# A change to a kernel

A Trainium2 kernel in Tile. Each change is traced through the code before it is run; then its result is given, and at the end why.

## The inputs

From the reference program:

~~~python
D_MODEL = 1024
BATCH = 1
SEQ = 1024
DEPTH = 1
CHUNK = 64
EPS = 1e-6
N_MOD = 6
D_HGRN = 512
D_S5 = 256
D_LRU = 256
D_MIX = D_HGRN + D_S5 + D_LRU
HGRN_HEADS = 4
HGRN_DK = D_HGRN // HGRN_HEADS
S5_GROUP = 16
S5_GROUPS = D_S5 // S5_GROUP
S5_STATE = 64
S5_DT_MIN = 0.001
S5_DT_MAX = 0.1
LRU_BLOCKS = 4
LRU_BLOCK = D_LRU // LRU_BLOCKS
CONV_W = 4
LRU_C = 8.0
PEER_HEADS = 8
N_KEYS = 128
N_EXPERTS = N_KEYS * N_KEYS
PEER_DQ = 256
PEER_TOPK = 16
PEER_BLOCK = 128
IN_COLS = 4 * D_HGRN + D_S5 + 2 * D_LRU
IN_SPLITS = (D_HGRN, 2 * D_HGRN, 3 * D_HGRN, 4 * D_HGRN, 4 * D_HGRN + D_S5, 4 * D_HGRN + D_S5 + D_LRU)
kernel_name = 'hybrid_hgrn2_s5_rglru_peer_adaln'
~~~

The reference program's inputs, by name, type and shape:

~~~text
x: float32 [1, 1024, 1024]
c: float32 [1, 1024]
w_mod: float32 [1, 1024, 6144]
b_mod: float32 [1, 6144]
g_mix: float32 [1, 1024]
w_in: float32 [1, 1024, 2816]
hgrn_lb_logits: float32 [1, 512]
s5_a_re: float32 [1, 16, 64]
s5_a_im: float32 [1, 16, 64]
s5_b_re: float32 [1, 16, 64, 16]
s5_b_im: float32 [1, 16, 64, 16]
s5_c_re: float32 [1, 16, 16, 64]
s5_c_im: float32 [1, 16, 16, 64]
s5_log_dt: float32 [1, 16]
s5_d: float32 [1, 256]
s5_w_glu: float32 [1, 256, 256]
s5_b_glu: float32 [1, 256]
lru_conv_w: float32 [1, 4, 256]
lru_conv_b: float32 [1, 256]
lru_w_a: float32 [1, 4, 64, 64]
lru_b_a: float32 [1, 256]
lru_w_x: float32 [1, 4, 64, 64]
lru_b_x: float32 [1, 256]
lru_lambda: float32 [1, 256]
g_branch: float32 [1, 1024]
w_out: float32 [1, 1024, 1024]
g_ffn: float32 [1, 1024]
peer_w_q: float32 [1, 1024, 2048]
peer_sub_keys: float32 [1, 2, 128, 128]
peer_u: float32 [1, 16384, 1024]
peer_v: float32 [1, 16384, 1024]
g_final: float32 [1024]
~~~

## The kernel

This version passes the check below.

~~~python
from contextlib import ExitStack
import math
import concourse.bass as bass
import concourse.tile as tile
from concourse import mybir
from concourse._compat import with_exitstack
from concourse.masks import make_identity
F32 = mybir.dt.float32
I32 = mybir.dt.int32
U32 = mybir.dt.uint32
U8 = mybir.dt.uint8
AF = mybir.ActivationFunctionType
OP = mybir.AluOpType
AX = mybir.AxisListType
SEQ = 1024
DM = 1024
KT = DM // 128
EPS = 1e-6
TB = 256
NB = SEQ // TB
NT = TB // 128
NH = 4
HP = 8
TOPK = 16
NK = 128
CANDS = [(a, TOPK // (a + 1)) for a in range(TOPK)]
NCAND = sum(n for _, n in CANDS)
NEG = -3.0e38
COL_Q, COL_F, COL_I, COL_G, COL_U, COL_X, COL_Z = 0, 512, 1024, 1536, 2048, 2304, 2560
VECS = [("c", 8), ("b_mod", 48), ("g_mix", 8), ("g_branch", 8), ("g_ffn", 8), ("hgrn_lb_logits", 4),
        ("s5_d", 2), ("s5_b_glu", 2), ("lru_conv_b", 2), ("lru_b_a", 2), ("lru_b_x", 2),
        ("lru_lambda", 2), ("lru_conv_w", 8), ("s5_a_re", 8), ("s5_a_im", 8)]
@with_exitstack
def trunk(ctx, tc, x, c, w_mod, b_mod, g_mix, w_in, hgrn_lb_logits, s5_a_re, s5_a_im, s5_b_re, s5_b_im,
          s5_c_re, s5_c_im, s5_log_dt, s5_d, s5_w_glu, s5_b_glu, lru_conv_w, lru_conv_b,
          lru_w_a, lru_b_a, lru_w_x, lru_b_x, lru_lambda, g_branch, w_out, g_ffn,
          peer_w_q, peer_sub_keys, peer_u, peer_v, g_final, out):
    nc = tc.nc
    V, S, G, P_, D = nc.vector, nc.scalar, nc.gpsimd, nc.tensor, nc.sync
    src = {"c": c, "b_mod": b_mod, "g_mix": g_mix, "g_branch": g_branch, "g_ffn": g_ffn,
           "hgrn_lb_logits": hgrn_lb_logits, "s5_d": s5_d, "s5_b_glu": s5_b_glu, "lru_conv_b": lru_conv_b,
           "lru_b_a": lru_b_a, "lru_b_x": lru_b_x, "lru_lambda": lru_lambda, "lru_conv_w": lru_conv_w,
           "s5_a_re": s5_a_re, "s5_a_im": s5_a_im}
    x, w_mod, w_in, w_out, w_q = x[0], w_mod[0], w_in[0], w_out[0], peer_w_q[0]
    u_tab, v_tab, out = peer_u[0], peer_v[0], out[0]
    const = ctx.enter_context(tc.tile_pool(name="const", bufs=1))
    wp = ctx.enter_context(tc.tile_pool(name="wp", bufs=4))
    xp = ctx.enter_context(tc.tile_pool(name="xp", bufs=2))
    hp_ = ctx.enter_context(tc.tile_pool(name="hp", bufs=1))
    pp = ctx.enter_context(tc.tile_pool(name="pp", bufs=1))
    t4 = ctx.enter_context(tc.tile_pool(name="t4", bufs=3))
    t2 = ctx.enter_context(tc.tile_pool(name="t2", bufs=6))
    sm = ctx.enter_context(tc.tile_pool(name="sm", bufs=2))
    up = ctx.enter_context(tc.tile_pool(name="up", bufs=4))
    vp = ctx.enter_context(tc.tile_pool(name="vp", bufs=2))
    ps = ctx.enter_context(tc.tile_pool(name="ps", bufs=4, space=bass.MemoryType.PSUM))
    ph = ctx.enter_context(tc.tile_pool(name="ph", bufs=2, space=bass.MemoryType.PSUM))
    pa = ctx.enter_context(tc.tile_pool(name="pa", bufs=1, space=bass.MemoryType.PSUM))
    def bank():
        return ps.tile([128, 512], F32, name="bank")
    def T4():
        return t4.tile([128, 1024], F32, name="t4")
    def T2():
        return t2.tile([128, 512], F32, name="t2")
    def mm(o, l, r, st, sp):
        P_.matmul(o, l, r, start=st, stop=sp)
    ident = const.tile([128, 128], F32, name="ident")
    make_identity(nc, ident)
    ones = const.tile([128, 128], F32, name="ones")
    V.memset(ones, 1.0)
    epsc = const.tile([128, 1], F32, name="epsc")
    V.memset(epsc, EPS)
    rows = T2()[:, 0:128]
    V.memset(rows, 0.0)
    col = {}
    r0 = 0
    for nm, n in VECS:
        ap = src[nm]
        if nm == "lru_conv_w":
            ap = ap[0].rearrange("w (k p) -> (w k) p", p=128)
        elif nm in ("s5_a_re", "s5_a_im"):
            ap = ap[0].rearrange("(k two) s -> k (two s)", two=2)
        else:
            ap = ap.rearrange("o (k p) -> (o k) p", p=128)
        S.dma_start(out=rows[r0:r0 + n], in_=ap)
        col[nm] = r0
        r0 += n
    cols = const.tile([128, 128], F32, name="cols")
    b0 = bank()
    P_.transpose(b0[:, 0:128], rows, ident)
    V.tensor_copy(cols, b0[:, 0:128])
    def cv(nm, i=0, n=None):
        a = col[nm] + i
        return cols[:, a:a + (1 if n is None else n)]
    cond = const.tile([128, KT], F32, name="cond")
    S.activation(cond, cv("c", 0, 8), AF.Silu)
    mod = const.tile([128, 48], F32, name="mod")
    def load_w(w, c0):
        t = wp.tile([128, KT, 128], F32, name="w")
        D.dma_start(out=t, in_=w[:, c0:c0 + 128].rearrange("(k p) n -> p k n", p=128))
        return t
    def load_w2(w, k0, c0):
        t = wp.tile([128, 2, 512], F32, name="w")
        D.dma_start(out=t, in_=w[k0 * 128:(k0 + 2) * 128, c0:c0 + 512].rearrange("(k p) n -> p k n", p=128))
        return t
    def mod_cols(a, n):
        pm = bank()
        for i in range(n):
            w = load_w(w_mod, (a + i) * 128)
            for k in range(KT):
                mm(pm[:, i:i + 1], w[:, k], cond[:, k:k + 1], k == 0, k == KT - 1)
        V.tensor_tensor(mod[:, a:a + n], pm[:, 0:n], cv("b_mod", a, n), OP.add)
    mod_cols(0, 16)
    gmod = const.tile([128, KT], F32, name="gmod")
    V.scalar_tensor_tensor(gmod, mod[:, 8:16], 1.0, cv("g_mix", 0, 8), op0=OP.add, op1=OP.mult)
    def load_x(t):
        xt = xp.tile([128, DM], F32, name="xt")
        D.dma_start(out=xt, in_=x[t * 128:(t + 1) * 128])
        return xt
    def rstd_rows(ss, n):
        r = sm.tile([128, 1], F32, name="rs", bufs=4)
        S.activation(r, ss, AF.Sqrt, bias=epsc, scale=1.0 / n)
        r2 = sm.tile([128, 1], F32, name="rs2", bufs=4)
        V.reciprocal(r2, r)
        return r2
    def sumsq(xt):
        scr = sm.tile([128, DM], mybir.dt.bfloat16, name="scs", bufs=1)
        ss = sm.tile([128, 1], F32, name="ss", bufs=4)
        S.activation(scr, xt, AF.Square, accum_out=ss)
        return ss
    it_ = t2.tile([128, 512], I32, name="t2")[:, 0:128]
    G.iota(it_, [[1, 128]], base=0, channel_multiplier=0)
    is_ = t2.tile([128, 512], I32, name="t2")[:, 0:128]
    G.iota(is_, [[0, 128]], base=0, channel_multiplier=1)
    xr_ = t2.tile([128, 512], I32, name="t2")[:, 0:128]
    V.tensor_tensor(xr_, it_, is_, OP.bitwise_xor)
    xf = T2()[:, 0:128]
    V.tensor_copy(xf, xr_)
    sf = T2()[:, 0:128]
    V.tensor_tensor(sf, it_, is_, OP.is_ge)
    xm = T2()[:, 0:128]
    V.scalar_tensor_tensor(xm, xf, 1.0, sf, op0=OP.add, op1=OP.mult)
    masks = const.tile([128, 8, 128], U8, name="masks")
    lo, hi = T2()[:, 0:128], None
    V.tensor_single_scalar(masks[:, 0], xm, 1.0, OP.is_equal)
    for m in range(7):
        b = 1 << m
        V.tensor_single_scalar(lo, xm, float(b + 1), OP.is_ge)
        V.scalar_tensor_tensor(masks[:, m + 1], xm, float(2 * b + 1), lo, op0=OP.is_lt, op1=OP.mult)
    lbt = const.tile([128, 4, 4], F32, name="lbt")
    lg = cv("hgrn_lb_logits", 0, 4)
    V.tensor_tensor(lbt[:, 0], lg, lg, OP.subtract)
    S.activation(lbt[:, 1], lbt[:, 0], AF.Exp)
    V.reciprocal(lbt[:, 2], lbt[:, 1])
    V.tensor_tensor(lbt[:, 3], lbt[:, 1], lbt[:, 2], OP.mult)
    lb = const.tile([128, 4], F32, name="lb")
    V.tensor_tensor(lb, lbt[:, 3], lbt[:, 3], OP.subtract)
    lb1 = const.tile([128, 4], F32, name="lb1")
    V.tensor_scalar(lb1, lb, -1.0, 1.0, op0=OP.mult, op1=OP.add)
    bd = const.tile([128, 4, 128], F32, name="bd")
    V.memset(bd, 0.0)
    for q in range(2):
        for e in range(2):
            S.dma_start(out=bd[64 * e:64 * e + 64, q, 64 * e:64 * e + 64], in_=lru_w_a[0, 2 * q + e])
            S.dma_start(out=bd[64 * e:64 * e + 64, 2 + q, 64 * e:64 * e + 64], in_=lru_w_x[0, 2 * q + e])
    sp = const.tile([128, 8, 2], F32, name="sp")
    lam = cv("lru_lambda", 0, 2)
    S.activation(sp[:, 0], lam, AF.Abs)
    S.activation(sp[:, 1], sp[:, 0], AF.Exp, scale=-1.0)
    V.tensor_scalar(sp[:, 2], sp[:, 1], 1.0, None, op0=OP.add)
    S.activation(sp[:, 3], sp[:, 2], AF.Ln)
    V.tensor_scalar(sp[:, 4], sp[:, 2], -1.0, 1e-30, op0=OP.add, op1=OP.max)
    V.reciprocal(sp[:, 5], sp[:, 4])
    V.tensor_tensor(sp[:, 5], sp[:, 5], sp[:, 3], OP.mult)
    V.tensor_tensor(sp[:, 5], sp[:, 5], sp[:, 1], OP.mult)
    V.tensor_single_scalar(sp[:, 6], sp[:, 2], 1.0, OP.is_equal)
    V.tensor_tensor(sp[:, 6], sp[:, 6], sp[:, 1], OP.mult)
    V.tensor_tensor(sp[:, 5], sp[:, 5], sp[:, 6], OP.add)
    V.tensor_scalar(sp[:, 7], lam, -1.0, 0.0, op0=OP.mult, op1=OP.max)
    V.tensor_tensor(sp[:, 7], sp[:, 7], sp[:, 5], OP.add)
    spp = const.tile([128, 2], F32, name="spp")
    spn = const.tile([128, 2], F32, name="spn")
    V.tensor_scalar(spp, sp[:, 7], 8.0, None, op0=OP.mult)
    V.tensor_scalar(spn, sp[:, 7], -8.0, None, op0=OP.mult)
    CW = [6.28125, 0.0019350051879882812, 3.0199159819567e-07]
    MAGIC = 12582912.0
    PI = 3.1415925
    def reduce_angle(a, n, tmp):
        V.tensor_scalar(tmp, a, 1.0 / (2.0 * math.pi), MAGIC, op0=OP.mult, op1=OP.add)
        V.tensor_scalar(tmp, tmp, MAGIC, None, op0=OP.subtract)
        for k in CW:
            V.scalar_tensor_tensor(a, tmp, -k, a, op0=OP.mult, op1=OP.add)
        V.tensor_scalar(a, a, PI, -PI, op0=OP.min, op1=OP.max)
    halfpi = const.tile([128, 1], F32, name="halfpi")
    V.memset(halfpi, math.pi / 2)
    def sincos(s_out, c_out, a, tmp):
        S.activation(s_out, a, AF.Sin)
        S.activation(tmp, a, AF.Abs)
        S.activation(c_out, tmp, AF.Sin, bias=halfpi, scale=-1.0)
    ld = const.tile([8, 2], F32, name="ld")
    S.dma_start(out=ld, in_=s5_log_dt.rearrange("o (k two) -> (o k) two", two=2))
    ldx = T2()[0:8, 0:128].rearrange("p (a b) -> p a b", a=2)
    V.tensor_copy(ldx, ld.unsqueeze(2).to_broadcast([8, 2, 64]))
    b1 = bank()
    P_.transpose(b1[:, 0:8], ldx.rearrange("k a b -> k (a b)"), ident[0:8, 0:8])
    z5 = const.tile([128, 16, 8], F32, name="z5")
    dtc, lre, lim, mag, th, sn, cs, tq, abr, abi, den, nr, zr_, zi_, ta, tb_ = [z5[:, i] for i in range(16)]
    S.activation(dtc, b1[:, 0:8], AF.Exp)
    V.tensor_single_scalar(lre, cv("s5_a_re", 0, 8), -1e-4, OP.min)
    V.tensor_copy(lim, cv("s5_a_im", 0, 8))
    V.tensor_tensor(mag, lre, dtc, OP.mult)
    S.activation(mag, mag, AF.Exp)
    V.tensor_tensor(th, lim, dtc, OP.mult)
    reduce_angle(th, 8, tq)
    sincos(sn, cs, th, tq)
    V.tensor_tensor(abr, mag, cs, OP.mult)
    V.tensor_tensor(abi, mag, sn, OP.mult)
    V.tensor_tensor(den, lre, lre, OP.mult)
    V.tensor_tensor(ta, lim, lim, OP.mult)
    V.tensor_tensor(den, den, ta, OP.add)
    V.reciprocal(den, den)
    V.tensor_scalar(nr, abr, 1.0, None, op0=OP.subtract)
    V.tensor_tensor(zr_, nr, lre, OP.mult)
    V.tensor_tensor(ta, abi, lim, OP.mult)
    V.tensor_tensor(zr_, zr_, ta, OP.add)
    V.tensor_tensor(zr_, zr_, den, OP.mult)
    V.tensor_tensor(zi_, abi, lre, OP.mult)
    V.tensor_tensor(ta, nr, lim, OP.mult)
    V.tensor_tensor(zi_, zi_, ta, OP.subtract)
    V.tensor_tensor(zi_, zi_, den, OP.mult)
    bre = T2()[:, 0:128].rearrange("p (k c) -> p k c", c=16)
    bim = T2()[:, 0:128].rearrange("p (k c) -> p k c", c=16)
    for t, a in ((bre, s5_b_re), (bim, s5_b_im)):
        S.dma_start(out=t, in_=a[0].rearrange("(k two) s c -> (two s) k c", two=2))
    bT = const.tile([128, 2, 8, 128], F32, name="bT")
    G.memset(bT, 0.0)
    zrb = zr_.unsqueeze(2).to_broadcast([128, 8, 16])
    zib = zi_.unsqueeze(2).to_broadcast([128, 8, 16])
    for ri in range(2):
        t1 = T2()[:, 0:128].rearrange("p (k c) -> p k c", c=16)
        t2_ = T2()[:, 0:128].rearrange("p (k c) -> p k c", c=16)
        V.tensor_tensor(t1, bre if ri == 0 else bim, zrb, OP.mult)
        V.tensor_tensor(t2_, bim if ri == 0 else bre, zib, OP.mult)
        bx = T2()[:, 0:256].rearrange("p (k e c) -> p k e c", e=2, c=16)
        V.memset(bx, 0.0)
        for e in range(2):
            pr = slice(64 * e, 64 * e + 64)
            V.tensor_tensor(bx[pr, :, e, :], t1[pr], t2_[pr], OP.subtract if ri == 0 else OP.add)
        bxf = bx.rearrange("p k e c -> p (k e c)")
        bb = bank()
        for q in range(2):
            P_.transpose(bb[:, q * 128:q * 128 + 128], bxf[:, q * 128:q * 128 + 128], ident)
        for k in range(8):
            pr = slice(32 * (k % 4), 32 * (k % 4) + 32)
            V.tensor_copy(bT[pr, ri, k], bb[pr, (k // 4) * 128:(k // 4) * 128 + 128])
    cT = const.tile([128, 2, 2, 128], F32, name="cT")
    for ri, a in ((0, s5_c_re), (1, s5_c_im)):
        cx = T2()[:, 0:256].rearrange("p (q e s) -> p q e s", q=2, e=2)
        V.memset(cx, 0.0)
        for g in range(16):
            S.dma_start(out=cx[16 * (g % 8):16 * (g % 8) + 16, g // 8, g % 2, :], in_=a[0, g])
        bb = bank()
        for q in range(2):
            P_.transpose(bb[:, q * 128:q * 128 + 128], cx[:, q].rearrange("p e s -> p (e s)"), ident)
        V.tensor_scalar(cT[:, ri], bb[:, 0:256].rearrange("p (q s) -> p q s", q=2),
                        1.0 if ri == 0 else -1.0, None, op0=OP.mult)
    tau = T2()[:, 0:128]
    G.iota(tau, [[1, 128]], base=1, channel_multiplier=0, allow_small_or_imprecise_dtypes=True)
    rotc = const.tile([128, 8, 128], F32, name="rotc")
    rots = const.tile([128, 8, 128], F32, name="rots")
    angf, atf = T4(), T4()
    for k in range(8):
        V.tensor_scalar(angf[:, k * 128:k * 128 + 128], tau, th[:, k:k + 1], None, op0=OP.mult)
    reduce_angle(angf, 1024, atf)
    sincos(rots.rearrange("p k t -> p (k t)"), rotc.rearrange("p k t -> p (k t)"), angf, atf)
    wglu = const.tile([128, 2, 256], F32, name="wglu")
    S.dma_start(out=wglu, in_=s5_w_glu[0].rearrange("(k p) n -> p k n", p=128))
    skT = const.tile([128, 2, 128], F32, name="skT")
    sk = T2()[:, 0:256].rearrange("p (a d) -> p a d", a=2)
    S.dma_start(out=sk, in_=peer_sub_keys[0].rearrange("a k d -> k a d"))
    bb = bank()
    for a in range(2):
        P_.transpose(bb[:, a * 128:a * 128 + 128], sk[:, a], ident)
    V.tensor_copy(skT, bb[:, 0:256].rearrange("p (a d) -> p a d", a=2))
    io50 = const.tile([128, NCAND], F32, name="io50")
    G.iota(io50, [[1, NCAND]], base=0, channel_multiplier=0, allow_small_or_imprecise_dtypes=True)
    gfin = const.tile([128, DM], F32, name="gfin")
    S.dma_start(out=gfin, in_=g_final.rearrange("(o d) -> o d", o=1).to_broadcast([128, DM]))
    state = const.tile([128, NH, 128], F32, name="state")
    V.memset(state, 0.0)
    s5s = const.tile([128, 2, 8], F32, name="s5s")
    V.memset(s5s, 0.0)
    xc_tail = const.tile([128, 2, 3], F32, name="xc_tail")
    V.memset(xc_tail, 0.0)
    lru_h = const.tile([128, 2], F32, name="lru_h")
    V.memset(lru_h, 0.0)
    bcast = {}
    x1d = tc.dram_tile([SEQ, DM], F32, name="x1d")
    gff = const.tile([128, KT], F32, name="gff")
    def bc_row(nm, c8):
        t = const.tile([128, DM], F32, name=nm)
        for half in range(2):
            bk = bank()
            for k in range(4):
                kk = 4 * half + k
                mm(bk[:, k * 128:k * 128 + 128], c8[:, kk:kk + 1].to_broadcast([128, 128]), ident, True, True)
            V.tensor_copy(t[:, half * 512:half * 512 + 512], bk)
        bcast[nm] = t
    def late_mod():
        mod_cols(16, 32)
        V.scalar_tensor_tensor(gff, mod[:, 32:40], 1.0, cv("g_ffn", 0, 8), op0=OP.add, op1=OP.mult)
        bc_row("gt1", mod[:, 16:24])
        bc_row("gt2", mod[:, 40:48])
    def branch_norm(y, ks, n):
        sq = [None] * len(ks)
        pb = bank()
        for i, k in enumerate(ks):
            s_ = t2.tile([128, TB], F32, name="sq", bufs=2)
            S.activation(s_, y[k], AF.Square)
            mm(pb[:, 0:TB], ones, s_, i == 0, i == len(ks) - 1)
        r = t2.tile([128, TB], F32, name="rb", bufs=2)
        S.activation(r, pb[:, 0:TB], AF.Sqrt, bias=epsc, scale=1.0 / n)
        V.reciprocal(r, r)
        for k in ks:
            V.scalar_tensor_tensor(y[k], y[k], cv("g_branch", k), r, op0=OP.mult, op1=OP.mult)
    def norm_T(xt, hT, j, sc_, sh_):
        r = rstd_rows(sumsq(xt), DM)
        xn = T4()
        V.tensor_scalar(xn, xt, r, None, op0=OP.mult)
        for half in range(2):
            bk = bank()
            for k in range(4):
                kk = 4 * half + k
                P_.transpose(bk[:, k * 128:k * 128 + 128], xn[:, kk * 128:kk * 128 + 128], ident)
            for k in range(4):
                kk = 4 * half + k
                S.activation(hT[:, kk, j * 128:j * 128 + 128], bk[:, k * 128:k * 128 + 128], AF.Identity,
                             bias=sh_[:, kk:kk + 1], scale=sc_[:, kk:kk + 1])
    def front(b, xts):
        hT = hp_.tile([128, KT, TB], F32, name="hT")
        for j in range(NT):
            norm_T(xts[j], hT, j, gmod, mod[:, 0:8])
        def proj(c0):
            w = load_w(w_in, c0)
            bk = bank()
            for k in range(KT):
                mm(bk[:, 0:TB], w[:, k], hT[:, k], k == 0, k == KT - 1)
            return bk[:, 0:TB]
        f = pp.tile([128, NH, TB], F32, name="f")
        q = pp.tile([128, NH, TB], F32, name="q")
        kk_ = pp.tile([128, NH, TB], F32, name="kk_")
        v = pp.tile([128, NT, 512], F32, name="v")
        u = pp.tile([128, 2, TB], F32, name="u")
        xc = pp.tile([128, 2, TB + 3], F32, name="xc")
        zg = pp.tile([128, 2, TB], F32, name="zg")
        for h in range(NH):
            S.activation(f[:, h], proj(COL_F + 128 * h), AF.Sigmoid)
            V.tensor_scalar(f[:, h], f[:, h], lb1[:, h:h + 1], lb[:, h:h + 1], op0=OP.mult, op1=OP.add)
            V.tensor_scalar(kk_[:, h], f[:, h], -1.0, 1.0, op0=OP.mult, op1=OP.add)
        for h in range(NH):
            S.activation(q[:, h], proj(COL_Q + 128 * h), AF.Silu)
        vb = [bank() for _ in range(NT)]
        for k0 in range(0, KT, 2):
            w = load_w2(w_in, k0, COL_I)
            for j in range(NT):
                for k in range(2):
                    mm(vb[j], hT[:, k0 + k, j * 128:j * 128 + 128], w[:, k], k0 + k == 0, k0 + k == KT - 1)
        for j in range(NT):
            S.copy(v[:, j], vb[j])
        V.tensor_copy(xc[:, :, 0:3], xc_tail)
        for i in range(2):
            S.copy(u[:, i], proj(COL_U + 128 * i))
        for i in range(2):
            S.copy(xc[:, i, 3:], proj(COL_X + 128 * i))
        V.tensor_copy(xc_tail, xc[:, :, TB:TB + 3])
        for i in range(2):
            S.activation(zg[:, i], proj(COL_Z + 128 * i), AF.Gelu_apprx_tanh)
        if b == 0:
            late_mod()
        yh = f
        for cc in range(NT):
            cs_ = slice(cc * 128, cc * 128 + 128)
            scT = t2.tile([128, NH, 128], F32, name="scT", bufs=2)
            G.memset(scT, 0.0)
            def level(m):
                pk = ph.tile([128, NH, 128], F32, name="pk")
                for h in range(NH):
                    mm(pk[:, h], kk_[:, h, cs_], q[:, h, cs_], True, True)
                V.copy_predicated(scT, masks[:, m].unsqueeze(1).to_broadcast([128, NH, 128]), pk)
            level(0)
            V.tensor_tensor(q[:, :, cs_], q[:, :, cs_], f[:, :, cs_], OP.mult)
            pr = f[:, :, cs_]
            for m in range(7):
                level(m + 1)
                bs = 1 << m
                n = 64 // bs
                qv = q[:, :, cs_].rearrange("p h (n e b) -> p h n e b", e=2, b=bs)
                kv = kk_[:, :, cs_].rearrange("p h (n e b) -> p h n e b", e=2, b=bs)
                prv = pr.rearrange("p h (n e) -> p h n e", e=2)
                prn = sm.tile([128, NH, n], F32, name=f"pr{m}")
                if bs == 1:
                    V.tensor_tensor(qv[:, :, :, 1, 0], qv[:, :, :, 1, 0], prv[:, :, :, 0], OP.mult)
                    V.tensor_tensor(kv[:, :, :, 0, 0], kv[:, :, :, 0, 0], prv[:, :, :, 1], OP.mult)
                else:
                    for h in range(NH):
                        V.tensor_tensor(qv[:, h, :, 1], qv[:, h, :, 1],
                                        prv[:, h, :, 0].unsqueeze(2).to_broadcast([128, n, bs]), OP.mult)
                        V.tensor_tensor(kv[:, h, :, 0], kv[:, h, :, 0],
                                        prv[:, h, :, 1].unsqueeze(2).to_broadcast([128, n, bs]), OP.mult)
                V.tensor_tensor(prn, prv[:, :, :, 0], prv[:, :, :, 1], OP.mult)
                pr = prn
            po = bank()
            for h in range(NH):
                hs = slice(h * 128, h * 128 + 128)
                mm(po[:, hs], v[:, cc, hs], scT[:, h], True, False)
                mm(po[:, hs], state[:, h], q[:, h, cs_], False, True)
            pt = bank()
            for h in range(NH):
                P_.transpose(pt[:, h * 128:h * 128 + 128], kk_[:, h, cs_], ident)
            kt = T2()
            S.copy(kt, pt)
            pst = bank()
            for h in range(NH):
                hs = slice(h * 128, h * 128 + 128)
                mm(pst[:, hs], kt[:, hs], v[:, cc, hs], True, True)
            for h in range(NH):
                V.scalar_tensor_tensor(state[:, h], state[:, h], pr[:, h], pst[:, h * 128:h * 128 + 128],
                                       op0=OP.mult, op1=OP.add)
            sq = T2()
            S.activation(sq, po, AF.Square)
            o_ = T2()
            S.copy(o_, po)
            pn = bank()
            mm(pn, ones, sq, True, True)
            rn = T2()
            S.activation(rn, pn, AF.Sqrt, bias=epsc, scale=1.0 / 128)
            V.reciprocal(rn, rn)
            V.tensor_tensor(yh[:, :, cs_], o_.rearrange("p (h t) -> p h t", h=NH),
                            rn.rearrange("p (h t) -> p h t", h=NH), OP.mult)
        g = pp.tile([128, NH, TB], F32, name="q")
        for h in range(NH):
            S.activation(g[:, h], proj(COL_G + 128 * h), AF.Silu)
        V.tensor_tensor(yh, yh, g, OP.mult)
        ys = t2.tile([128, 2, TB], F32, name="ys", bufs=1)
        for cc in range(NT):
            cs_ = slice(cc * 128, cc * 128 + 128)
            for qg in range(2):
                kq = slice(4 * qg, 4 * qg + 4)
                wr, wi, zr, zi, t_ = [T2().rearrange("p (k t) -> p k t", k=4) for _ in range(5)]
                pb = [bank().rearrange("p (k t) -> p k t", k=4) for _ in range(2)]
                for j in range(4):
                    for ri in range(2):
                        mm(pb[ri][:, j], bT[:, ri, 4 * qg + j], u[:, qg, cs_], True, True)
                V.tensor_tensor(wr, pb[0], rotc[:, kq], OP.mult)
                V.tensor_tensor(t_, pb[1], rots[:, kq], OP.mult)
                V.tensor_tensor(wr, wr, t_, OP.add)
                V.tensor_tensor(wi, pb[1], rotc[:, kq], OP.mult)
                V.tensor_tensor(t_, pb[0], rots[:, kq], OP.mult)
                V.tensor_tensor(wi, wi, t_, OP.subtract)
                for k in range(4):
                    kk = 4 * qg + k
                    for ri, (zz, ww) in enumerate(((zr, wr), (zi, wi))):
                        V.tensor_tensor_scan(zz[:, k], mag[:, kk:kk + 1].to_broadcast([128, 128]), ww[:, k],
                                             s5s[:, ri, kk:kk + 1], OP.mult, OP.add)
                V.tensor_tensor(wr, zr, rotc[:, kq], OP.mult)
                V.tensor_tensor(t_, zi, rots[:, kq], OP.mult)
                V.tensor_tensor(wr, wr, t_, OP.subtract)
                V.tensor_tensor(wi, zr, rots[:, kq], OP.mult)
                V.tensor_tensor(t_, zi, rotc[:, kq], OP.mult)
                V.tensor_tensor(wi, wi, t_, OP.add)
                V.tensor_copy(s5s[:, 0, kq], wr[:, :, 127])
                V.tensor_copy(s5s[:, 1, kq], wi[:, :, 127])
                py = bank()
                for j in range(4):
                    js = slice(32 * j, 32 * j + 32)
                    mm(py[js, 0:128], cT[:, 0, qg, js], wr[:, j], True, False)
                    mm(py[js, 0:128], cT[:, 1, qg, js], wi[:, j], False, True)
                V.scalar_tensor_tensor(ys[:, qg, cs_], u[:, qg, cs_], cv("s5_d", qg), py[:, 0:128],
                                       op0=OP.mult, op1=OP.add)
        S.activation(ys, ys, AF.Gelu_apprx_tanh)
        for qo in range(2):
            pg = bank()
            for qi in range(2):
                mm(pg[:, 0:TB], wglu[:, qi, qo * 128:qo * 128 + 128], ys[:, qi], qi == 0, qi == 1)
            S.activation(u[:, qo], pg[:, 0:TB], AF.Sigmoid, bias=cv("s5_b_glu", qo))
        V.tensor_tensor(u, u, ys, OP.mult)
        xv = t2.tile([128, 2, TB], F32, name="xv", bufs=1)
        ga = t2.tile([128, 2, TB], F32, name="ga", bufs=1)
        gi = t2.tile([128, 2, TB], F32, name="gi", bufs=1)
        aw = t2.tile([128, 2, TB], F32, name="aw", bufs=1)
        for i in range(2):
            V.tensor_scalar(xv[:, i], xc[:, i, 0:TB], cv("lru_conv_w", i), cv("lru_conv_b", i),
                            op0=OP.mult, op1=OP.add)
            for w in range(1, 4):
                V.scalar_tensor_tensor(xv[:, i], xc[:, i, w:w + TB], cv("lru_conv_w", 2 * w + i), xv[:, i],
                                       op0=OP.mult, op1=OP.add)
        for i in range(2):
            pg = bank()
            mm(pg[:, 0:TB], bd[:, i], xv[:, i], True, True)
            mm(pg[:, TB:2 * TB], bd[:, 2 + i], xv[:, i], True, True)
            S.activation(ga[:, i], pg[:, 0:TB], AF.Sigmoid, bias=cv("lru_b_a", i))
            S.activation(gi[:, i], pg[:, TB:2 * TB], AF.Sigmoid, bias=cv("lru_b_x", i))
        for i in range(2):
            S.activation(aw[:, i], ga[:, i], AF.Tanh, scale=spp[:, i:i + 1])
            S.activation(ga[:, i], ga[:, i], AF.Exp, scale=spn[:, i:i + 1])
        V.tensor_tensor(gi, gi, xv, OP.mult)
        V.tensor_scalar(xv, aw, 1.0, None, op0=OP.add)
        V.reciprocal(xv, xv)
        V.tensor_tensor(aw, aw, xv, OP.mult)
        S.activation(aw, aw, AF.Sqrt, scale=2.0)
        V.tensor_tensor(gi, gi, aw, OP.mult)
        for i in range(2):
            V.tensor_tensor_scan(xv[:, i], ga[:, i], gi[:, i], lru_h[:, i:i + 1], OP.mult, OP.add)
            V.tensor_copy(lru_h[:, i:i + 1], xv[:, i, TB - 1:TB])
        V.tensor_tensor(zg, xv, zg, OP.mult)
        y = [yh[:, h] for h in range(NH)] + [u[:, i] for i in range(2)] + [zg[:, i] for i in range(2)]
        branch_norm(y, [0, 1, 2, 3], 512)
        branch_norm(y, [4, 5], 256)
        branch_norm(y, [6, 7], 256)
        for half in range(2):
            po = [bank() for _ in range(NT)]
            for k0 in range(0, KT, 2):
                w = load_w2(w_out, k0, half * 512)
                for j in range(NT):
                    for k in range(2):
                        mm(po[j], y[k0 + k][:, j * 128:j * 128 + 128], w[:, k], k0 + k == 0, k0 + k == KT - 1)
            hs = slice(half * 512, half * 512 + 512)
            for j in range(NT):
                t = T2()
                V.tensor_tensor(t, po[j], bcast["gt1"][:, hs], OP.mult)
                V.tensor_tensor(xts[j][:, hs], xts[j][:, hs], t, OP.add)
        h2s = []
        h2T = hp_.tile([128, KT, TB], F32, name="hT")
        for j in range(NT):
            D.dma_start(out=x1d[(b * NT + j) * 128:(b * NT + j + 1) * 128], in_=xts[j])
            norm_T(xts[j], h2T, j, gff, mod[:, 24:32])
            h2 = xp.tile([128, DM], F32, name="h2", bufs=3)
            for half in range(2):
                bk = bank()
                for k in range(4):
                    kk = 4 * half + k
                    P_.transpose(bk[:, k * 128:k * 128 + 128], h2T[:, kk, j * 128:j * 128 + 128], ident)
                S.copy(h2[:, half * 512:half * 512 + 512], bk)
            h2s.append(h2)
        vals = [sm.tile([128, 16, TOPK], F32, name="vals", bufs=2) for _ in range(NT)]
        inds = [sm.tile([128, 16, TOPK], U32, name="inds", bufs=2) for _ in range(NT)]
        for hpi in range(2 * HP):
            w = load_w(w_q, hpi * 128)
            bk = bank()
            for k in range(KT):
                mm(bk[:, 0:TB], w[:, k], h2T[:, k], k == 0, k == KT - 1)
            qT = t2.tile([128, TB], F32, name="qT", bufs=2)
            S.copy(qT, bk[:, 0:TB])
            bs = bank()
            for j in range(NT):
                mm(bs[:, j * 128:j * 128 + 128], qT[:, j * 128:j * 128 + 128], skT[:, hpi % 2], True, True)
            sc = t2.tile([128, TB], F32, name="sc", bufs=2)
            S.copy(sc, bs[:, 0:TB])
            for j in range(NT):
                sj = sc[:, j * 128:j * 128 + 128]
                top16(vals[j][:, hpi], inds[j][:, hpi], sj, 128)
        res = []
        for j in range(NT):
            res.append(route(vals[j], inds[j]))
        return h2s, res
    def top16(vo, io, s_, n):
        rest = sm.tile([128, n], F32, name=f"rest{n}")
        V.max(vo[:, 0:8], s_)
        V.max_index(io[:, 0:8], vo[:, 0:8], s_)
        V.match_replace(rest, vo[:, 0:8], s_, NEG)
        V.max(vo[:, 8:16], rest)
        V.max_index(io[:, 8:16], vo[:, 8:16], rest)
    def route(vals, inds):
        vv = vals.rearrange("p (h e) k -> p h e k", e=2)
        fi = sm.tile([128, 16, TOPK], F32, name="fi", bufs=1)
        V.tensor_copy(fi, inds)
        fv = fi.rearrange("p (h e) k -> p h e k", e=2)
        V.tensor_scalar(fv[:, :, 0], fv[:, :, 0], float(NK), None, op0=OP.mult)
        cand = sm.tile([128, HP, NCAND], F32, name="cand", bufs=1)
        cidx = sm.tile([128, HP, NCAND], F32, name="cidx", bufs=1)
        o = 0
        for a, n in CANDS:
            if n > 1:
                for dst, s_ in ((cand, vv), (cidx, fv)):
                    V.tensor_tensor(dst[:, :, o:o + n], s_[:, :, 1, 0:n],
                                    s_[:, :, 0, a:a + 1].to_broadcast([128, HP, n]), OP.add)
                o += n
        m = NCAND - o
        for dst, s_ in ((cand, vv), (cidx, fv)):
            V.tensor_tensor(dst[:, :, o:], s_[:, :, 0, TOPK - m:], s_[:, :, 1, 0:1].to_broadcast([128, HP, m]), OP.add)
        best = sm.tile([128, HP, TOPK], F32, name="best", bufs=1)
        pos = sm.tile([128, HP, TOPK], U32, name="pos", bufs=1)
        for h in range(HP):
            top16(best[:, h], pos[:, h], cand[:, h], NCAND)
        pf = sm.tile([128, HP, TOPK], F32, name="pf", bufs=1)
        V.tensor_copy(pf, pos)
        ef = sm.tile([128, HP, TOPK], F32, name="ef", bufs=1)
        for h in range(HP):
            oh = sm.tile([128, TOPK, NCAND], F32, name="oh", bufs=1)
            V.tensor_tensor(oh, io50.unsqueeze(1).to_broadcast([128, TOPK, NCAND]),
                            pf[:, h].unsqueeze(2).to_broadcast([128, TOPK, NCAND]), OP.is_equal)
            V.tensor_tensor(oh, oh, cidx[:, h].unsqueeze(1).to_broadcast([128, TOPK, NCAND]), OP.mult)
            V.tensor_reduce(ef[:, h], oh, AX.X, OP.add)
        eid = sm.tile([128, HP * TOPK], I32, name="eid", bufs=4)
        V.tensor_copy(eid, ef.rearrange("p h k -> p (h k)"))
        gate = sm.tile([128, HP, TOPK], F32, name="gate", bufs=4)
        V.tensor_tensor(gate, best, best[:, :, 0:1].to_broadcast([128, HP, TOPK]), OP.subtract)
        S.activation(gate, gate, AF.Exp)
        gs = sm.tile([128, HP], F32, name="gs")
        V.tensor_reduce(gs, gate, AX.X, OP.add)
        V.reciprocal(gs, gs)
        V.tensor_tensor(gate, gate, gs.unsqueeze(2).to_broadcast([128, HP, TOPK]), OP.mult)
        return eid, gate
    NS = HP * TOPK
    def experts(t, h2, eid, gate):
        act = sm.tile([128, NS], F32, name="act")
        for k in range(NS):
            ur = up.tile([128, DM], F32, name="ur")
            G.indirect_dma_start(out=ur, out_offset=None, in_=u_tab,
                                 in_offset=bass.IndirectOffsetOnAxis(ap=eid[:, k:k + 1], axis=0))
            scr = sm.tile([128, DM], mybir.dt.bfloat16, name="scr", bufs=1)
            V.scalar_tensor_tensor(scr, ur, 1.0, h2, op0=OP.mult, op1=OP.mult, accum_out=act[:, k:k + 1])
        wgt = sm.tile([128, NS], F32, name="wgt")
        S.activation(wgt, act, AF.Gelu_apprx_tanh)
        V.tensor_tensor(wgt, wgt, gate.rearrange("p h k -> p (h k)"), OP.mult)
        acc = pa.tile([128, DM], F32, name="acc")
        for k in range(NS):
            vr = vp.tile([128, DM], F32, name="vr")
            G.indirect_dma_start(out=vr, out_offset=None, in_=v_tab,
                                 in_offset=bass.IndirectOffsetOnAxis(ap=eid[:, k:k + 1], axis=0))
            dg = sm.tile([128, 128], F32, name="dg", bufs=3)
            S.activation(dg, ident, AF.Copy, scale=wgt[:, k:k + 1])
            for half in range(2):
                hs = slice(half * 512, half * 512 + 512)
                mm(acc[:, hs], dg, vr[:, hs], k == 0, k == NS - 1)
        tmp = T4()
        V.tensor_tensor(tmp, acc, bcast["gt2"], OP.mult)
        xt = T4()
        D.dma_start(out=xt, in_=x1d[t * 128:(t + 1) * 128])
        V.tensor_tensor(tmp, tmp, xt, OP.add)
        r = rstd_rows(sumsq(tmp), DM)
        V.scalar_tensor_tensor(tmp, tmp, r, gfin, op0=OP.mult, op1=OP.mult)
        D.dma_start(out=out[t * 128:(t + 1) * 128], in_=tmp)
    for b in range(NB):
        xts = [load_x(b * NT + j) for j in range(NT)]
        h2s, res = front(b, xts)
        for j in range(NT):
            experts(b * NT + j, h2s[j], *res[j])
_INS = ['x', 'c', 'w_mod', 'b_mod', 'g_mix', 'w_in', 'hgrn_lb_logits', 's5_a_re', 's5_a_im', 's5_b_re', 's5_b_im',
        's5_c_re', 's5_c_im', 's5_log_dt', 's5_d', 's5_w_glu', 's5_b_glu', 'lru_conv_w', 'lru_conv_b',
        'lru_w_a', 'lru_b_a', 'lru_w_x', 'lru_b_x', 'lru_lambda', 'g_branch', 'w_out', 'g_ffn',
        'peer_w_q', 'peer_sub_keys', 'peer_u', 'peer_v', 'g_final']
_OUTS = [((1, 1024, 1024), 'float32')]
def kernel(**inputs):
    import numpy as _np
    import concourse.bacc as _bacc
    import concourse.tile as _tile
    from concourse import mybir as _mybir
    from concourse.bass_utils import run_bass_kernel_spmd as _run
    nc = _bacc.Bacc("TRN2", target_bir_lowering=False, num_devices=1)
    arrays, args = {}, []
    for name in _INS:
        a = _np.ascontiguousarray(inputs[name])
        arrays[f"in_{name}_dram"] = a
        args.append(nc.dram_tensor(f"in_{name}_dram", a.shape, _mybir.dt.from_np(a.dtype), kind="ExternalInput").ap())
    for i, (shape, dtype) in enumerate(_OUTS):
        dt = _mybir.dt.from_np(_np.dtype(dtype))
        args.append(nc.dram_tensor(f"out_{i}_dram", shape, dt, kind="ExternalOutput").ap())
    with _tile.TileContext(nc) as tc:
        trunk(tc, *args)
    r = _run(nc, [arrays], core_ids=[0])
    got = tuple(r.results[0][f"out_{i}_dram"] for i in range(len(_OUTS)))
    return got[0]
~~~

## The check

Each version is built for the chip and then run in the instruction-level simulator with its race detector on. The run must end, and the outputs must be finite and agree with the reference within bounds. A version can fail by a data race, a semaphore race, a deadlock, NaN or inf, wrong values, a read of memory that it has not written, or a refusal by the build. The simulator fills memory that was never written with NaN and refuses most reads of bytes that still belong to an earlier tile. Tile gives a tile its slot at its first write; tiles of one tag take their slots in the order in which the code first writes them, while other ready work may be reordered; a deadlock over slots is found when the kernel is built.

## Change 1, to the kernel above

~~~diff
--- before.py
+++ after.py
@@ -48,10 +48,10 @@
     xp = ctx.enter_context(tc.tile_pool(name="xp", bufs=2))
     hp_ = ctx.enter_context(tc.tile_pool(name="hp", bufs=1))
     pp = ctx.enter_context(tc.tile_pool(name="pp", bufs=1))
-    t4 = ctx.enter_context(tc.tile_pool(name="t4", bufs=3))
+    t4 = ctx.enter_context(tc.tile_pool(name="t4", bufs=1))
     t2 = ctx.enter_context(tc.tile_pool(name="t2", bufs=6))
     sm = ctx.enter_context(tc.tile_pool(name="sm", bufs=2))
-    up = ctx.enter_context(tc.tile_pool(name="up", bufs=4))
+    up = ctx.enter_context(tc.tile_pool(name="up", bufs=3))
     vp = ctx.enter_context(tc.tile_pool(name="vp", bufs=2))
     ps = ctx.enter_context(tc.tile_pool(name="ps", bufs=4, space=bass.MemoryType.PSUM))
     ph = ctx.enter_context(tc.tile_pool(name="ph", bufs=2, space=bass.MemoryType.PSUM))
@@ -117,15 +117,15 @@
         xt = xp.tile([128, DM], F32, name="xt")
         D.dma_start(out=xt, in_=x[t * 128:(t + 1) * 128])
         return xt
-    def rstd_rows(ss, n):
-        r = sm.tile([128, 1], F32, name="rs", bufs=4)
+    def rstd_rows(ss, n, p=""):
+        r = sm.tile([128, 1], F32, name=p + "rs")
         S.activation(r, ss, AF.Sqrt, bias=epsc, scale=1.0 / n)
-        r2 = sm.tile([128, 1], F32, name="rs2", bufs=4)
+        r2 = sm.tile([128, 1], F32, name=p + "rs2")
         V.reciprocal(r2, r)
         return r2
-    def sumsq(xt):
-        scr = sm.tile([128, DM], mybir.dt.bfloat16, name="scs", bufs=1)
-        ss = sm.tile([128, 1], F32, name="ss", bufs=4)
+    def sumsq(xt, p=""):
+        scr = sm.tile([128, DM], mybir.dt.bfloat16, name=p + "scs", bufs=1)
+        ss = sm.tile([128, 1], F32, name=p + "ss")
         S.activation(scr, xt, AF.Square, accum_out=ss)
         return ss
     it_ = t2.tile([128, 512], I32, name="t2")[:, 0:128]
@@ -633,12 +633,12 @@
             for half in range(2):
                 hs = slice(half * 512, half * 512 + 512)
                 mm(acc[:, hs], dg, vr[:, hs], k == 0, k == NS - 1)
-        tmp = T4()
+        tmp = t4.tile([128, DM], F32, name="fin", bufs=1)
         V.tensor_tensor(tmp, acc, bcast["gt2"], OP.mult)
-        xt = T4()
+        xt = t4.tile([128, DM], F32, name="x1", bufs=1)
         D.dma_start(out=xt, in_=x1d[t * 128:(t + 1) * 128])
         V.tensor_tensor(tmp, tmp, xt, OP.add)
-        r = rstd_rows(sumsq(tmp), DM)
+        r = rstd_rows(sumsq(tmp, "f"), DM, "f")
         V.scalar_tensor_tensor(tmp, tmp, r, gfin, op0=OP.mult, op1=OP.mult)
         D.dma_start(out=out[t * 128:(t + 1) * 128], in_=tmp)
     for b in range(NB):
~~~

### Trace

**Step 1. The hunks.**
- Hunk 1: pool `t4` goes from `bufs=3` to `bufs=1`, which sets the slot count of every `t4` tile without its own `bufs`. Pool `up` goes from 4 to 3, which touches tag `ur`.
- Hunk 2: `rstd_rows` and `sumsq` take a prefix `p`. Tags `rs`, `rs2`, `ss` go from 4 slots to the 2 of pool `sm`. `scs` keeps one slot.
- Hunk 3: in `experts`, `tmp` becomes `t4.tile([128, DM], F32, name="fin", bufs=1)` and `xt` becomes tag `x1` with one slot. The norm there uses tags `fscs`, `fss`, `frs`, `frs2`.

**Step 2. Space.** Before, tag `t4` held 3 slots of 1024 fp32, or 3 x 4096 = 12288 bytes a partition. Now there are `t4`, `fin` and `x1` at 4096 each, again 12288. `up` drops one 4096-byte slot. `fscs` adds 1024 x 2 = 2048 bytes. The [128, 1] tags were 3 x 4 = 12 slots and are now 6 tags x 2 = 12 slots. The net is about 2048 bytes less, so SBUF does not overflow where the earlier version fitted.

**Step 3. Who calls `T4()` now?** The helper is unchanged: `return t4.tile([128, 1024], F32, name="t4")`. It names no `bufs`, so the tag gets the pool's one slot. The remaining callers are `angf, atf = T4(), T4()` in the setup and `xn = T4()` in `norm_T`. The two calls in `experts` have left the tag.

`norm_T` needs one tile at a time. `xn` is written by `V.tensor_scalar(xn, xt, r, None, op0=OP.mult)` and read by eight transposes, after which nothing touches it. The next call's `xn` waits for those reads, and they need only a PSUM `bank` and `ident`. One slot suffices there.

**Step 4. Do `angf` and `atf` live at the same time?** By hand:
- k = 0: `V.tensor_scalar(angf[:, k * 128:k * 128 + 128], tau, th[:, k:k + 1], None, op0=OP.mult)` writes columns 0 to 127 of `angf`. This first write takes the only slot of tag `t4`.
- k = 3 writes columns 384 to 511 and k = 7 writes columns 896 to 1023 of the same tile.
- Then `reduce_angle(angf, 1024, atf)` begins with `V.tensor_scalar(tmp, a, 1.0 / (2.0 * math.pi), MAGIC, op0=OP.mult, op1=OP.add)`. Here `a` is `angf` and `tmp` is `atf`. It is the first write of `atf`, so `atf` must get a slot of tag `t4` here.

The slot count is 1 and `angf` holds it. Could `angf` be released before this write? A release depends on all accessors of the tile. Those that follow in the code are:
- the same `V.tensor_scalar`, which reads `a`;
- three `V.scalar_tensor_tensor(a, tmp, -k, a, op0=OP.mult, op1=OP.add)`, which read and write `a` and read `tmp`;
- the clamp `V.tensor_scalar(a, a, PI, -PI, op0=OP.min, op1=OP.max)`;
- in `sincos`, `S.activation(s_out, a, AF.Sin)` and `S.activation(tmp, a, AF.Abs)`.

The three `scalar_tensor_tensor` instructions read `atf`, so they need its first write. That write needs the slot of `angf`, and that slot is freed only after those instructions. Even the first writer of `atf` is itself a reader of `angf`. The cycle is closed, and no schedule breaks it.

**Step 5. Could the two tiles avoid sharing a slot?** Both calls go through the same line with `name="t4"`, the same shape and no tag of their own. The kernel relies on such naming elsewhere: `it_`, `is_` and `xr_` are made with `name="t2"` to share the tag of `T2()`, and `g` is made with `name="q"` to reuse the slot of `q`. Tiles of one tag share the pool's `bufs` slots, here one. Nothing in the diff touches `angf, atf = T4(), T4()` or gives `atf` its own buffer. The same helper `reduce_angle(th, 8, tq)` is harmless earlier, since `th` and `tq` are slices of the one tile `z5`. With the former three slots the pair fitted, so the cycle is new with this change.

**Step 6. `ur` with three slots.** Each trip of the first expert loop gathers into `ur`, and `V.scalar_tensor_tensor(scr, ur, 1.0, h2, ...)` is its only reader. Trips 0, 1 and 2 fill three slots, trip 3 waits for the reader of trip 0, and trip 127 waits for trip 124. Only depth is lost.

**Step 7. The prefixed norm tags.** In `experts`, `sumsq(tmp, "f")` writes `fscs` and `fss` through one activation with `accum_out=ss`. `frs` is written by the Sqrt and read by the reciprocal, and `frs2` is written there before the final multiply reads it. Each is written before it is read. In `norm_T` the unprefixed tags have two slots, and at most one tile of each is needed by a given call. No operand changes dtype or memory, so legality is unaltered.

**Step 8. `fin` and `x1`.** Could these single slots form a second cycle? `fin` is first written from `acc` and `bcast["gt2"]`, `x1` from the load of `x1d`, and the add reads both. They have separate tags, so both can be live. For the next token tile, `fin` waits for the store to `out`, and `x1` waits for the add. Neither of those waits on the next tile. This part closes.

**Step 9. Weighing.** The extra tags in `experts` replace two of the three old slots, yet the setup pair at `angf, atf` still needs two slots of tag `t4` at once and has one. This is certain on every schedule and lies in the setup, before `front` is reached for block 0. Nothing found elsewhere competes with it. The forecast is that the build's scheduling finds no slot for the first write of `atf` and reports a deadlock.

Verdict before the run: it deadlocks (chance of passing: 3 in 100).

### Result

The version deadlocked.

~~~text
DeadlockException: Deadlock detected!
Tile xt_6271 (needed by I-6272, InstDMACopy from kernel.py::118) is waiting for a slot of tag 'xt' (without tag= or offset=, a tile's tag is its name) of pool 'xp' (bufs=2); all of that tag's slots are held by xt_533, xt_535.
Tile scT_6543 (needed by I-6544, InstMemset from kernel.py::384) is waiting for a slot of tag 'scT' (without tag= or offset=, a tile's tag is its name) of pool 't2' (bufs=2); all of that tag's slots are held by scT_1154, scT_1304.
Tile t4_490 (needed by I-499, InstTensorScalarPtr from kernel.py::189) is waiting for a slot of tag 't4' (without tag= or offset=, a tile's tag is its name) of pool 't4' (bufs=1); all of that tag's slots are held by t4_489.
Tile w_655 (needed by I-656, InstDMACopy from kernel.py::100) is waiting for a slot of tag 'w' (without tag= or offset=, a tile's tag is its name) of pool 'wp' (bufs=4); all of that tag's slots are held by w_599, w_613, w_627, w_641.
If the tiles on a line above must be live at the same time, raise bufs= for their tag or give some of them another tag.
  line 669, in kernel: with _tile.TileContext(nc) as tc:
~~~

## Trying a fix

Step 4 found this fault: `t4_490`, waited for by I-499, is `atf`, and the holder `t4_489` is `angf`, under `bufs=1`. A repair must give `atf` another slot; tag `fin`, idle during the setup, supplies one without adding bytes. The other waits are likely consequences.

~~~diff
--- before.py
+++ after.py
@@ -269,5 +269,6 @@
     rotc = const.tile([128, 8, 128], F32, name="rotc")
     rots = const.tile([128, 8, 128], F32, name="rots")
-    angf, atf = T4(), T4()
+    angf = T4()
+    atf = t4.tile([128, DM], F32, name="fin", bufs=1)
     for k in range(8):
         V.tensor_scalar(angf[:, k * 128:k * 128 + 128], tau, th[:, k:k + 1], None, op0=OP.mult)
~~~

`angf` takes the slot of `t4` and `atf` that of `fin`, so both live through `reduce_angle` and `sincos`. Their last readers need neither slot, and the first `xn` and the first `tmp` of `experts` only wait for them. The shape is that of `fin`, so the space total stays where step 2 put it. A second cycle behind this one is the remaining risk, but each single-slot tag now seems to need one tile at a time. Chance of passing: 93 in 100.

The patched version passed the check.

The run confirms the cause, but the patched version was not run on a chip. The patch cures the fault and keeps every hunk of the change. It gives up little: the first `tmp` of `experts` now also waits until the setup has finished with `atf`, but `acc`, which that write reads, already depends on `rotc`, the result of the last read of `atf`. Tag `x1`, with the same shape and likewise idle in the setup, would be another place for `atf`, but no run tested it. No hunk was tested alone.

## Why change 1 failed

The rule comes from the slot statement under "The check" and from the message: a tile takes its slot at its first write, and tiles of one tag that live together need as many slots. An instruction that reads one such tile and first writes another therefore needs two. Before the change, `bufs=3` on pool `t4` covered the pair.

On a chip. The build stops while the instructions are being ordered, so no program exists and nothing reaches a chip.

The trace in hindsight. The forecast was right. Steps 4 and 5 decided it and hold: the first write of `atf` needs a second slot, and both tiles share one tag. Recounted: three old `t4` slots are 12288 bytes, and so are `t4`, `fin` and `x1` together; the twelve [128, 1] slots also stay twelve. The deadlock left steps 6 to 8 open. The patched version ran with three `ur` slots, the prefixed norm tags and single slots for `fin` and `x1`, and passed, so these hunks hold together for the check. Step 7 has one slip, which does not touch the forecast: of the unprefixed tags in `norm_T`, `scs` has one slot and not two, as step 1 says; one call needs only one. No second fault showed.

To carry over. When a change cuts a pool's default `bufs`, list every remaining caller of that tag, setup code included, and count the tiles live together; an instruction that reads one tile and first writes another of the same tag needs two slots.
